# A change to a kernel

A Trainium2 kernel in raw Bass. Each change is traced through the code before it is run; then its result is given, and at the end why.

## The inputs

From the reference program:

~~~python
D_MODEL = 1024
BATCH = 1
SEQ = 256
DEPTH = 2
CHUNK = 64
QBLOCK = 128
HEAD_DIM = 64
N_GROUPS = 4
GROUP_HEADS = D_MODEL // (N_GROUPS * HEAD_DIM)
GROUP_WIDTH = GROUP_HEADS * HEAD_DIM
D_MIX = N_GROUPS * GROUP_WIDTH
IDX_HEADS = 8
IDX_DIM = 32
TOPK_MAX = 256
T5_BUCKETS = 32
T5_MAX_DIST = 128
Q_LORA = 192
KV_LORA = 128
MLA_NOPE = HEAD_DIM
MLA_ROPE = HEAD_DIM // 2
MLA_V = HEAD_DIM
ROPE_THETA = 10000.0
LEFT_CHUNKS = 8
MAX_REL = 256
N_EXPERTS = 64
TOP_K = 8
D_EXPERT = D_MODEL // 4
D_SHARED = D_EXPERT
ROUTED_SCALE = 2.5
ALPHA = (2 * DEPTH) ** 0.25
BETA = (8 * DEPTH) ** -0.25
LN_EPS = 1e-5
RMS_EPS = 1e-6
IN_SIZES = (3 * GROUP_WIDTH, GROUP_HEADS, 3 * GROUP_WIDTH, IDX_HEADS * IDX_DIM, IDX_DIM, IDX_HEADS,
            Q_LORA, KV_LORA, MLA_ROPE, 3 * GROUP_WIDTH)
IN_SPLITS = tuple(int(v) for v in np.cumsum(IN_SIZES)[:-1])
D_IN = sum(IN_SIZES)
kernel_name = 'hybrid_fox_dsa_mla_chunkband_moe_deepnorm'
_drawn_inputs = setup_inputs
def setup_inputs(seed: int = 0) -> dict:
    key = jax.random.key(seed)
    ks = jax.random.split(key, 20)
    def nrm(k, shape, scale):
        return jax.random.normal(k, shape, jnp.float32) * scale
    return {
        'x': nrm(ks[0], (BATCH, SEQ, D_MODEL), 1.0),
        'w_in': nrm(ks[1], (DEPTH, D_MODEL, D_IN), D_MODEL ** -0.5),
        'b_forget': jax.random.uniform(ks[2], (DEPTH, GROUP_HEADS), jnp.float32, 1.0, 4.0),
        'mla_q_norm': 1.0 + nrm(ks[3], (DEPTH, Q_LORA), 0.02),
        'mla_kv_norm': 1.0 + nrm(ks[4], (DEPTH, KV_LORA), 0.02),
        'w_mla_uq': nrm(ks[5], (DEPTH, Q_LORA, GROUP_HEADS * (MLA_NOPE + MLA_ROPE)), Q_LORA ** -0.5),
        'w_mla_ukv': nrm(ks[6], (DEPTH, KV_LORA, GROUP_HEADS * (MLA_NOPE + MLA_V)), KV_LORA ** -0.5),
        't5_rel_bias': nrm(ks[7], (T5_BUCKETS, GROUP_HEADS), 0.5),
        'chunk_rel_bias': nrm(ks[8], (DEPTH, GROUP_HEADS, 2 * MAX_REL + 1), 0.5),
        'w_out': nrm(ks[9], (DEPTH, D_MIX, D_MODEL), BETA * D_MIX ** -0.5),
        'ln1_g': 1.0 + nrm(ks[10], (DEPTH, D_MODEL), 0.02),
        'ln1_b': nrm(ks[11], (DEPTH, D_MODEL), 0.02),
        'w_router': nrm(ks[12], (DEPTH, D_MODEL, N_EXPERTS), D_MODEL ** -0.5),
        'router_bias': nrm(ks[13], (DEPTH, N_EXPERTS), 0.01),
        'w_exp_gu': nrm(ks[14], (DEPTH, N_EXPERTS, D_MODEL, 2 * D_EXPERT), D_MODEL ** -0.5),
        'w_exp_down': nrm(ks[15], (DEPTH, N_EXPERTS, D_EXPERT, D_MODEL), BETA * D_EXPERT ** -0.5),
        'w_sh_gu': nrm(ks[16], (DEPTH, D_MODEL, 2 * D_SHARED), D_MODEL ** -0.5),
        'w_sh_down': nrm(ks[17], (DEPTH, D_SHARED, D_MODEL), BETA * D_SHARED ** -0.5),
        'ln2_g': 1.0 + nrm(ks[18], (DEPTH, D_MODEL), 0.02),
        'ln2_b': nrm(ks[19], (DEPTH, D_MODEL), 0.02),
    }
def setup_inputs(seed=0):
    import zlib
    import numpy as np
    out = dict(_drawn_inputs(seed))
    spreads = {}
    factors = {'mla_q_norm': 8.0, 'mla_kv_norm': 8.0}
    for name, (base, spread) in spreads.items():
        noise = np.random.default_rng([zlib.crc32(name.encode()), seed]).standard_normal(out[name].shape)
        drawn = base * np.exp(spread * noise) if base else spread * noise
        out[name] = __import__('jax').numpy.asarray(drawn.astype(out[name].dtype))
    for name, factor in factors.items():
        out[name] = (out[name] * factor).astype(out[name].dtype)
    return out
~~~

## The kernel

This version passes the check below. Parts that the changes do not touch are left out, as marked.

~~~python
from contextlib import ExitStack
import concourse.bass as bass
from concourse import mybir
F32 = mybir.dt.float32
F32R = mybir.dt.float32r
ALU = mybir.AluOpType
ACT = mybir.ActivationFunctionType
AX_X = mybir.AxisListType.X
P = 128
BIG = -1e30
TAKEN = -3e38
LN_EPS = 1e-5
RMS_EPS = 1e-6
ROUTED_SCALE = 2.5
HANKEL = 384
def build(nc, x, w_in, b_forget, mla_q_norm, mla_kv_norm, w_mla_uq, w_mla_ukv, t5_rel_bias,
          chunk_rel_bias, w_out, ln1_g, ln1_b, w_router, router_bias, w_exp_gu, w_exp_down,
          w_sh_gu, w_sh_down, ln2_g, ln2_b, rope_tab, t5_onehot, ones_row, out):
    _, SEQ, D = x.shape
    DEPTH = w_in.shape[0]
    NE, FF = w_exp_gu.shape[1], w_exp_down.shape[2]
    NT = SEQ // P
    KC = D // P
    FC = FF // P
    NH = b_forget.shape[1]
# ... lines 26 to 34 left out
    ALPHA = float((2 * DEPTH) ** 0.25)
# ... lines 36 to 42 left out
    UNITS = [(IQ, 256), (IK, CKV - IK), (CKV, BAND - CKV), (FOX + 512, 256 + NH), (DSA, 256), (DSA + 256, 256),
             (DSA + 512, 256), (FOX, 256), (FOX + 256, 256), (BAND, 256), (BAND + 256, 256), (BAND + 512, 256)]
    LAST_JOB = [0, 2, 3, 5, 6, 7, 8, 9, 10, 11, 12, 13]
    NIN = len(UNITS)
    NOUT = D // 256
    NPRE = NIN + NOUT
    RING = 6
    SLOT_F = KC * (256 + NH)
    NX = NE + 1
    PAIRS = NE // 2
    def slot(k):
        return (k + RING - (NPRE + 3) % RING) % RING
    def fills(k):
        return sum(slot(j) == slot(k) for j in range(k))
    PER_SLOT = [fills(NPRE + 3 + s) + PAIRS for s in range(RING)]
    assert slot(NPRE + 3) == 0
    NJOBS, STEPS = 14, 8
    ctx = ExitStack()
    with ctx:
        at = [nc.sbuf_base + (-nc.sbuf_base) % 64]
        def sb(name, shape, dt=F32, where=None):
            cur = at if where is None else where
            size = 4
            for n in shape[1:]:
                size *= n
            t = nc.alloc_sbuf_tensor_at(name, shape, dt, offset=cur[0])
            cur[0] += size + (-size) % 32
            return t
        def sem(name):
            return ctx.enter_context(nc.semaphore(name))
        x_tok = sb("x_tok", [P, NT, D])
        x_hi = sb("x_hi", [P, KC, SEQ], F32R)
        x_lo = sb("x_lo", [P, KC, SEQ], F32R)
        t5_bias = sb("t5_bias", [P, 2, 2, SEQ])
        ln_g = sb("ln_g", [P, D])
        ln_b = sb("ln_b", [P, D])
        ident = sb("ident", [P, P])
        causal = sb("causal", [P, SEQ])
        block = sb("block", [P, SEQ])
# ... lines 82 to 95 left out
        stats = sb("stats", [P, NT, 2, 6])
        mean_var = sb("mean_var", [P, NT, 2])
        rstd = sb("rstd", [P, NT, 1])
        scores = sb("scores", [P, NT, NE])
# ... lines 100 to 104 left out
        t5_w = sb("t5_w", [32, NH])
        raw = sb("raw", [P, RING, SLOT_F])
        shared_base = at[0]
        gu_hi = sb("gu_hi", [P, 2, KC, 2 * FF], F32R)
        gu_lo = sb("gu_lo", [P, 2, KC, 2 * FF], F32R)
        dn_hi = sb("dn_hi", [P, 2, FC, D], F32R)
        dn_lo = sb("dn_lo", [P, 2, FC, D], F32R)
# ... lines 112 to 123 stand in the diff
        cq_t = sb("cq_t", [P, 2, SEQ], where=w)
        ckv_t = sb("ckv_t", [P, SEQ], where=w)
        band_bias = sb("band_bias", [P, 2, 2, SEQ], where=w)
# ... lines 127 to 142 left out
        row_sum = sb("row_sum", [P, 2, NH], where=w)
        row_inv = sb("row_inv", [P, 2, NH], where=w)
# ... lines 145 to 150 stand in the diff
        relu0 = sb("relu0", [P, IH, P], where=ew)
        hankel = sb("hankel", [P, NH, SEQ], where=ew)
        pw = list(w)
# ... lines 154 to 157 left out
        assert pw[0] <= w[0] and w[0] <= shared_end, (pw[0], w[0], shared_end)
        assert w[0] <= shared_end, (w[0], shared_end)
# ... lines 160 to 166 stand in the diff
        x_loaded = sem("x_loaded")
        consts_loaded = sem("consts_loaded")
        pool_step = sem("pool_step")
        consts_built = sem("consts_built")
# ... lines 171 to 178 stand in the diff
        PARAMS = 12
        PER = {}
        START = {}
        def layer_sem(name, n, start=0):
            s = sem(name)
            PER[s], START[s] = n, start
# ... lines 185 to 192 stand in the diff
        job_sb = layer_sem("job_sb", NJOBS)
        idx_ps = layer_sem("idx_ps", NT)
# ... lines 195 to 213 left out
        qk_ps = layer_sem("qk_ps", STEPS)
        max_ready = layer_sem("max_ready", STEPS)
        exp_done = layer_sem("exp_done", STEPS)
        probs_ready = layer_sem("probs_ready", STEPS)
        probs_t_ps = layer_sem("probs_t_ps", STEPS)
# ... lines 219 to 226 stand in the diff
        router_ps = layer_sem("router_ps", 1)
        scores_ready = layer_sem("scores_ready", 1)
# ... lines 229 to 232 left out
        gate_loaded = [layer_sem(f"gate_loaded{b}", 16 * (NE // 2 + 1 - b)) for b in range(2)]
        gu_done = layer_sem("gu_done", NX, 1)
# ... lines 235 to 241 stand in the diff
        def unit_loaded(layer, k, extra=0):
            s = slot(k)
            return raw_loaded[s], layer * (16 * PER_SLOT[s]) + extra + 16 * (fills(k) + 1)
        def slot_count(layer, n, s):
            before = PER_SLOT[s] - PAIRS
            if isinstance(n, int):
                return layer * (16 * PER_SLOT[s]) + 16 * before
            return layer * (16 * PER_SLOT[s]) + (n - s // 3 - 1) * 8 + 16 * (before + 1)
        def read(sp, layer, k):
# ... lines 251 to 257 stand in the diff
        def in_slot(k, n):
            return raw[:, slot(k), 0:KC * n].rearrange("p (c n) -> p c n", c=KC)
        def expert_units(e, s0):
            return [raw[:, s0 + u, 0:4 * 2 * FF].rearrange("p (c n) -> p c n", c=4) for u in range(2)] \
# ... lines 262 to 270 left out
        prog = ctx.enter_context(nc.Block())
        @prog.sync
# ... lines 273 to 280 stand in the diff
                for k in range(NPRE + 3):
                    if k < RING:
                        sp.wait_ge(split_done, done(layer, split_done, 0))
                    else:
                        read(sp, layer, k - RING)
                    if k < NIN:
                        n = UNITS[k][1]
                        sp.dma_start(in_slot(k, n), w_in_unit(layer, k)).then_inc(raw_loaded[slot(k)], 16)
                    elif k < NPRE:
                        c0 = 256 * (k - NIN)
                        sp.dma_start(in_slot(k, 256),
                                     w_out[layer, :, c0:c0 + 256].rearrange("(c p) n -> p c n", p=P))\
                            .then_inc(raw_loaded[slot(k)], 16)
                    else:
                        u = k - NPRE
                        sp.dma_start(expert_units(0, slot(NPRE))[u], expert_sources(w_sh_gu[layer], w_sh_down[layer])[u])\
                            .then_inc(raw_loaded[slot(k)], 16)
                for s in range(RING):
                    k = NPRE + 3 + s - RING
                    if k < NPRE:
                        read(sp, layer, k)
                    else:
                        sp.wait_ge(split_done, done(layer, split_done, k - NPRE + 1))
                    e = s // 3
# ... lines 305 to 311 stand in the diff
                    for s in range(RING):
                        sp.wait_ge(split_done, done(layer, split_done, pair * RING + (3 - RING + s + 1)))
                        e = s // 3
                        sp.dma_start(expert_units(0, 3 * e)[s % 3],
                                     expert_sources(w_exp_gu[layer, pair * 2 + e], w_exp_down[layer, pair * 2 + e])[s % 3])\
                            .then_inc(raw_loaded[s], 16)
            sp.wait_ge(x_next, done(DEPTH, x_next, 0))
            for t in range(NT):
                sp.dma_start(out[0, t * P:(t + 1) * P, :], x_tok[:, t, :]).then_inc(x_stored, 16)
            sp.wait_ge(x_stored, 16 * NT)
        @prog.gpsimd
        def _(pool):
            pool.memset(ident[:], 0.0).then_inc(pool_step, 1)
            pool.memset(causal[:], 0.0).then_inc(pool_step, 1)
            pool.memset(block[:], 0.0).then_inc(pool_step, 1)
            pool.memset(head_rows[:], 0.0).then_inc(pool_step, 1)
            pool.wait_ge(pool_step, 4)
            pool.affine_select(out=ident[:], in_=ident[:], compare_op=ALU.not_equal, fill=1.0, base=0,
                               pattern=[[-1, P]], channel_multiplier=1).then_inc(consts_built, 1)
            pool.affine_select(out=causal[:], in_=causal[:], compare_op=ALU.is_ge, fill=BIG, base=P,
                               pattern=[[-1, SEQ]], channel_multiplier=1).then_inc(consts_built, 1)
# ... lines 333 to 352 stand in the diff
                return last
            def rows(o, wt, c0, n):
                for t in range(NT):
                    for c in range(KC):
# ... lines 357 to 359 left out
            for s in (gu_done, down_done):
                pe.sem_inc(s, 1)
            with pe.Fori(0, DEPTH) as layer:
# ... lines 363 to 370 left out
                def project_t(j, k):
                    wt, o = unit(k), job(j)
                    columns(o[:, 0:SEQ], wt, 0, P)
                    columns(o[:, SEQ:2 * SEQ], wt, P, P).then_inc(job_ps, 1)
                def project_v(j, k):
                    wt, o = unit(k), job(j)
                    rows(o, wt, 0, GW).then_inc(job_ps, 1)
                def index_dots(t):
                    wd = P * (t + 1)
                    for h in range(IH):
                        r, i = h % 4, h // 4
                        last = nc.tensor.matmul(ps[:, r, i * wd:(i + 1) * wd],
# ... lines 383 to 390 stand in the diff
                columns(job(1)[0:IDM, 0:SEQ], wt, 0, IDM).then_inc(job_ps, 1)
                rows(job(2), wt, IDM, IH + QL).then_inc(job_ps, 1)
                wt = unit(2)
                rows(job(3), wt, 0, KVL + ROPE).then_inc(job_ps, 1)
                wt = unit(3)
                rows(job(4), wt, 0, GW).then_inc(job_ps, 1)
                columns(job(5)[0:NH, 0:SEQ], wt, GW, NH).then_inc(job_ps, 1)
# ... lines 398 to 451 left out
                def query_key(i):
                    g, _, t = PLAN[i]
                    if i >= 2:
                        pe.wait_ge(max_ready, done(layer, max_ready, i - 1))
                    o = qk_out(i, t)
                    for h in range(NH):
                        if g == "mla":
                            q, k = mq_t[:, h, t * P:(t + 1) * P], mk_t[:, h, 0:P * (t + 1)]
                        else:
                            r0, (qt, kt) = HD * (h % 2), qk_t[g]
                            q, k = qt[r0:r0 + HD, h // 2, t * P:(t + 1) * P], kt[r0:r0 + HD, h // 2, 0:P * (t + 1)]
                        last = nc.tensor.matmul(o[:, h % 2, h // 2, :], q, k, start=True, stop=True)
                    last.then_inc(qk_ps, 1)
# ... lines 465 to 474 left out
                def values(i):
# ... lines 476 to 479 left out
                    for h in range(NH):
                        r0 = HD * (h % 2)
                        for s in range(t + 1):
                            last = nc.tensor.matmul(ps[r0:r0 + HD, 6 + i % 2, (h // 2) * P:(h // 2 + 1) * P],
                                                    v_tok[g][:, s, h * HD:(h + 1) * HD],
                                                    probs_t[:, i % 2, s, 2 * (h % 2) + h // 2, :],
# ... lines 486 to 511 stand in the diff
                        last = nc.tensor.matmul(ps[:, 2, t * NE:(t + 1) * NE], x_t[:, c, t * P:(t + 1) * P],
                                                w_rt[:, c, :], start=(c == 0), stop=(c == KC - 1))
                last.then_inc(router_ps, 1)
                def gate_up(n, b):
                    for f in range(2 * FC):
                        o = ps[:, 2 * b + f // 2, SEQ * (f % 2):SEQ * (f % 2 + 1)]
                        for c in range(KC):
                            if f == 0 and c % 4 == 0:
                                pe.wait_ge(split_done, done(layer, split_done, n * 3 + (1 + c // 4)))
                            hi, lo = gu_hi[:, b, c, f * P:(f + 1) * P], gu_lo[:, b, c, f * P:(f + 1) * P]
# ... lines 522 to 525 left out
                def down(n, b):
                    pe.wait_ge(a_ready, done(layer, a_ready, n + 1))
                    pe.wait_ge(split_done, done(layer, split_done, n * 3 + 3))
# ... lines 529 to 550 left out
                        gate_up(n + 1, 1 - b)
                        down(n, b)
# ... lines 553 to 565 stand in the diff
                first = REL // 2 - (P - 1)
                for dst, src in (
# ... lines 568 to 577 left out
                        (ln_g[:], ln1_g[layer].partition_broadcast(P)),
                        (ln_b[:], ln1_b[layer].partition_broadcast(P))):
                    act.dma_start(dst, src).then_inc(params_loaded, 16)
                act.dma_start(gate_bc[:, 0, :], ones_row.partition_broadcast(P)).then_inc(gate_loaded[0], 16)
# ... lines 582 to 587 stand in the diff
                    last = nc.scalar.copy(ik_t[IDM * r:IDM * (r + 1), :], o[0:IDM, 0:SEQ])
                last.then_inc(job_sb, 1)
                o = bank(2)[:, 0:NT * (IH + QL)].rearrange("p (t n) -> p t n", t=NT)
                nc.scalar.mul(iw[:], o[:, :, 0:IH], float(IH ** -0.5 * IDM ** -0.5))
                nc.scalar.copy(cq_tok[:], o[:, :, IH:])
                for t in range(NT):
                    if t:
                        act.drain()
# ... lines 596 to 599 left out
                for t in range(NT):
                    act.drain()
                    last = nc.scalar.activation(square[:, 0:KVL], o[:, t, 0:KVL], ACT.Square, accum_out=sum_sq[:, t, 1:2])
                last.then_inc(job_sb, 1)
                act.wait_ge(var_ready, done(layer, var_ready, 1))
                nc.scalar.activation(rms[:], rms[:], ACT.Sqrt).then_inc(root_ready, 1)
                nc.scalar.copy(v_tok["fox"][:].rearrange("p t n -> p (t n)"), bank(4)).then_inc(job_sb, 1)
# ... lines 607 to 610 left out
                def relus(t, dst):
                    act.wait_ge(idx_ps, done(layer, idx_ps, 2 - t))
                    wd = P * (t + 1)
                    for r in range(4):
# ... lines 615 to 626 stand in the diff
                nc.scalar.activation(f_abs[:], f_abs[:], ACT.Ln).then_inc(f_log_ready, 1)
                act.wait_ge(latent_ps, done(layer, latent_ps, 1))
# ... lines 629 to 631 left out
                nc.scalar.mul(qk_t["fox"][0][:].rearrange("p a t -> p (a t)"), bank(9), HD ** -0.5).then_inc(job_sb, 1)
                nc.scalar.copy(qk_t["fox"][1][:].rearrange("p a t -> p (a t)"), bank(10)).then_inc(job_sb, 1)
# ... lines 634 to 641 left out
                nc.scalar.mul(qk_t["band"][0][:].rearrange("p a t -> p (a t)"), bank(11), HD ** -0.5).then_inc(job_sb, 1)
                act.wait_ge(mla_v_ps, done(layer, mla_v_ps, 1))
                nc.scalar.copy(v_tok["mla"][:].rearrange("p t n -> p (t n)"), ps[:, 0, :]).then_inc(mla_v_sb, 1)
                nc.scalar.copy(qk_t["band"][1][:].rearrange("p a t -> p (a t)"), bank(12)).then_inc(job_sb, 1)
# ... lines 646 to 651 left out
                nc.scalar.copy(v_tok["band"][:].rearrange("p t n -> p (t n)"), bank(13)).then_inc(job_sb, 1)
                for i in range(STEPS + 2):
# ... lines 654 to 671 left out
                    if i >= 2:
                        j = i - 2
                        _, place, t = PLAN[j]
# ... lines 675 to 688 stand in the diff
                    if u < 2:
                        dst = gu_hi[:, b, 4 * u:4 * u + 4, :].rearrange("p c n -> p (c n)")
# ... lines 691 to 698 stand in the diff
                last.then_inc(gates_t_sb, 1)
                act.wait_ge(gates_t_sb, done(layer, gates_t_sb, 1))
# ... lines 701 to 706 left out
                with act.Fori(0, PAIRS) as pair:
                    for b in range(2):
                        n = pair * 2 + b
                        act.wait_ge(gu_done, done(layer, gu_done, n))
                        for u in range(2):
                            split_hi(n + 1, u, 1 - b, 3 * b + u)
                        silus(n, b)
                        act.dma_start(gate_bc[:, 1 - b, :], gates_dram[pair * 2 + b].partition_broadcast(P))\
                            .then_inc(gate_loaded[1 - b], 16)
# ... lines 716 to 770 stand in the diff
                    .then_inc(var_ready, 1)
                dve.wait_ge(root_ready, done(layer, root_ready, 1))
                nc.vector.reciprocal(rms[:], rms[:])
                dve.drain()
# ... lines 775 to 780 left out
                def index_scores(t, relu):
# ... lines 782 to 784 left out
                    for h in range(1, IH):
                        dve.drain()
                        nc.vector.scalar_tensor_tensor(drop[t][:], relu[:, h, :], iw[:, t, h:h + 1], drop[t][:],
                                                       ALU.mult, ALU.add)
                    dve.drain()
                    nc.vector.memset(drop[t][0:CHUNK, wd - CHUNK:wd], BIG)
                def keep_top(t):
                    for _ in range(NSEL // 8):
                        dve.drain()
                        nc.vector.max(idx_top[:], drop[t][:])
                        dve.drain()
                        nc.vector.match_replace(drop[t][:], idx_top[:], drop[t][:], TAKEN)
                    dve.drain()
# ... lines 798 to 800 left out
                nc.vector.tensor_scalar(f_abs[:], f_abs[:], 1.0, None, ALU.add).then_inc(f_one_ready, 1)
                index_scores(0, relu0)
                dve.wait_ge(f_log_ready, done(layer, f_log_ready, 1))
                nc.vector.tensor_tensor_scan(decay[:], f_abs[:], f_neg[:], 0.0, ALU.add, ALU.subtract).then_inc(decay_ready, 1)
# ... lines 805 to 807 left out
                dve.drain()
                for t in range(NT):
                    wd = P * (t + 1)
                    for h in range(NH):
                        last = nc.vector.scalar_tensor_tensor(
# ... lines 813 to 818 stand in the diff
                dve.drain()
                for t in range(NT):
                    for i, (half, cs) in enumerate(((0, 0), (1, 1), (1, 0), (0, 1))):
                        nc.vector.tensor_tensor(rope_ab[:, i, t], rope_in[:, t, :, half * RH:(half + 1) * RH],
                                                rope_cs[:, t, cs:cs + 1, :].to_broadcast([P, NH + 1, RH]), ALU.mult)
                dve.drain()
# ... lines 825 to 835 left out
                for i in range(STEPS + 1):
                    if i < STEPS:
# ... lines 838 to 840 left out
                        src = qk_out(i, t)
                        lg = logits[:, i % 2, :, 0:wd]
                        dst = lg.rearrange("p (r h) s -> p r h s", r=2)
# ... lines 844 to 852 left out
                        dve.drain()
                        if g == "dsa":
                            nc.vector.tensor_tensor(lg, lg, drop[t][:].unsqueeze(1).to_broadcast([P, NH, wd]), ALU.add)
                            dve.drain()
                        nc.vector.tensor_reduce(neg_max[:, i % 2, :], lg, AX_X, ALU.max, negate=True).then_inc(max_ready, 1)
                    if i >= 1:
# ... lines 859 to 861 left out
                        nc.vector.reciprocal(row_inv[:, j % 2, :], row_sum[:, j % 2, :])
                        dve.drain()
# ... lines 864 to 871 stand in the diff
                    nc.vector.tensor_copy(x_t[:, 2 * b:2 * b + 2, :].rearrange("p c t -> p (c t)"), ps[:, 4 + b, :])
                    nc.vector.tensor_tensor(x_lo[:, 2 * b:2 * b + 2, :].rearrange("p c t -> p (c t)"), ps[:, 4 + b, :],
                                            x_hi[:, 2 * b:2 * b + 2, :].rearrange("p c t -> p (c t)"), ALU.subtract)\
                        .then_inc(xt2_sb, 1)
                dve.wait_ge(scores_ready, done(layer, scores_ready, 1))
                nc.vector.tensor_tensor(biased[:], scores[:], rt_bias[:].unsqueeze(1).to_broadcast([P, NT, NE]), ALU.add)
                dve.drain()
                for t in range(NT):
                    nc.vector.max(top8[:, t, :], biased[:, t, :])
                dve.drain()
                for t in range(NT):
                    nc.vector.match_replace(biased[:, t, :], top8[:, t, :], biased[:, t, :], TAKEN)
                dve.drain()
                nc.vector.tensor_scalar(biased[:], biased[:], TAKEN, None, ALU.is_equal)
                dve.drain()
                nc.vector.tensor_tensor(scores[:], scores[:], biased[:], ALU.mult)
                dve.drain()
                nc.vector.tensor_reduce(gate_sum[:, :, 0], scores[:], AX_X, ALU.add)
                dve.drain()
                nc.vector.reciprocal(gate_sum[:], gate_sum[:])
                dve.drain()
                for t in range(NT):
# ... lines 894 to 907 stand in the diff
                    nc.vector.tensor_tensor(gated[:], ps[:, 2 * b + 1, :].rearrange("p (c t) -> p c t", c=FC),
                                            gate_bc[:, b, :].unsqueeze(1).to_broadcast([P, FC, SEQ]), ALU.mult)
                    dve.drain()
                    dve.wait_ge(silu_done, done(layer, silu_done, n + 1))
                    nc.vector.tensor_tensor(gated[:], gated[:], silu[:], ALU.mult)
                    dve.drain()
                    dve.wait_ge(down_done, done(layer, down_done, n))
# ... lines 915 to 922 stand in the diff
                        for u in range(2):
                            split_lo(n + 1, u, 1 - b, 3 * b + u)
                        dve.wait_ge(gate_loaded[b], done(layer, gate_loaded[b], (pair + 1) * 16))
                        gate(n, b)
                        split_lo(n + 1, 2, 1 - b, 3 * b + 2)
                dve.wait_ge(gate_loaded[0], done(layer + 1, gate_loaded[0], 0))
# ... lines 929 to 935 stand in the diff
def _rope_table(seq, half):
# ... lines 937 to 941 left out
def _t5_onehot(buckets, seq, width):
# ... lines 943 to 945 left out
    half = buckets // 2
# ... lines 947 to 971 left out
~~~

## The check

Each version is built for the chip and then run in the instruction-level simulator with its race detector on. The run must end, and the outputs must be finite and agree with the reference within bounds. A version can fail by a data race, a semaphore race, a deadlock, NaN or inf, wrong values, a read of memory that it has not written, or a refusal by the build. The simulator fills memory that was never written with NaN and refuses most reads of bytes that still belong to an earlier tile. The race detector takes semaphore waits and drains, with what follows from them, as order. Queue order serves between TensorE's matmuls and transposes, except in the row-tile case below; on another engine it does not order a compute instruction's write after an earlier compute instruction's read, whatever the distance. It also counts as data races, when nothing orders them, two engines on one PSUM bank and 32-partition quadrant, reads included; two matmuls from different row tiles of one tiling mode into one bank and quadrant; and two Pool instructions in which different Q7 cores both read or both write the same 16 partitions, the cores being counted from each operand's start partition. A wait on an engine's compute instruction covers its earlier compute instructions. Most reads of SBUF or PSUM bytes last written under another tensor's name are refused, padding included.

## Change 1, to the kernel above

~~~diff
--- before.py
+++ after.py
@@ -112,12 +112,15 @@
         shared_end = at[0]
         assert shared_end <= nc.sbuf_usable_end, (shared_end, nc.sbuf_usable_end)
         w = [shared_base]
-        x_t = sb("x_t", [P, KC, SEQ], where=w)
-        mixed_t = sb("mixed_t", [P, KC, SEQ], where=w)
+        w2 = [shared_base + KC * 2 * FF * 4]
+        x_t = sb("x_t", [P, KC, SEQ], where=w2)
+        mixed_t = sb("mixed_t", [P, KC, SEQ], where=w2)
         iq_t = sb("iq_t", [P, 2, SEQ], where=w)
         ik_t = sb("ik_t", [P, SEQ], where=w)
         qk_t = {g: (sb(f"{g}_q_t", [P, 2, SEQ], where=w), sb(f"{g}_k_t", [P, 2, SEQ], where=w))
                 for g in ("fox", "dsa", "band")}
+        assert w[0] <= shared_base + KC * 2 * FF * 4
+        w = w2
         v_tok = {g: sb(f"{g}_v", [P, NT, GW], where=w) for g in ("fox", "dsa", "mla", "band")}
         mq_t = sb("mq_t", [MQ, NH, SEQ], where=w)
         mk_t = sb("mk_t", [MQ, NH, SEQ], where=w)
@@ -145,6 +148,7 @@
         idx_top = sb("idx_top", [P, 8], where=w)
         lw = list(w)
         logits = sb("logits", [P, 2, NH, SEQ], where=w)
+        t5_hankel = sb("t5_hankel", [P, NH, SEQ], where=list(lw))
         relu1 = sb("relu1", [P, IH, SEQ], where=lw)
         ew = list(w)
         probs = sb("probs", [P, 2, NH, SEQ], where=w)
@@ -160,7 +164,6 @@
         sw = [shared_base]
         t5_hot = sb("t5_hot", [32, HANKEL], where=sw)
         t5_row = sb("t5_row", [NH, HANKEL], where=sw)
-        assert sw[0] <= shared_base + KC * SEQ * 4
         ps = ctx.enter_context(nc.psum_tensor("ps", [P, 8, 512], F32))
         t5_dram = nc.dram_tensor("t5_by_distance", (NH, HANKEL), F32, kind="Internal").ap()
         gates_dram = nc.dram_tensor("gates_by_expert", (NE, SEQ), F32, kind="Internal").ap()
@@ -171,8 +174,9 @@
         t5_ps = sem("t5_ps")
         t5_sb = sem("t5_sb")
         t5_stored = sem("t5_stored")
-        t5_hankel = sem("t5_hankel")
+        t5_reloaded = sem("t5_reloaded")
         t5_ready = sem("t5_ready")
+        t5_loaded = sem("t5_loaded")
         raw_loaded = [sem(f"raw_loaded{s}") for s in range(RING)]
         params_loaded = sem("params_loaded")
         ln2_loaded = sem("ln2_loaded")
@@ -185,8 +189,9 @@
             return s
         split_done = layer_sem("split_done", 3 * NX, 1)
         hi_done = layer_sem("hi_done", 3 * NX)
-        var_ready = layer_sem("var_ready", 3)
-        root_ready = layer_sem("root_ready", 3)
+        var_ready = layer_sem("var_ready", 1 + 2 * NT)
+        root_ready = layer_sem("root_ready", 1 + 2 * NT)
+        band_ready = layer_sem("band_ready", 1)
         xt_ps = layer_sem("xt_ps", 4)
         xt_sb = layer_sem("xt_sb", 4)
         job_ps = layer_sem("job_ps", NJOBS)
@@ -219,8 +224,8 @@
         probs_t_sb = layer_sem("probs_t_sb", STEPS)
         pv_ps = layer_sem("pv_ps", STEPS)
         pv_sb = layer_sem("pv_sb", STEPS)
-        outproj_ps = layer_sem("outproj_ps", NOUT)
-        x_mid = layer_sem("x_mid", 1)
+        outproj_ps = layer_sem("outproj_ps", NOUT + 1)
+        x_mid = layer_sem("x_mid", NT)
         xt2_ps = layer_sem("xt2_ps", 4)
         x_hi_sb = layer_sem("x_hi_sb", 4)
         xt2_sb = layer_sem("xt2_sb", 4)
@@ -235,7 +240,7 @@
         silu_done = layer_sem("silu_done", NX)
         a_ready = layer_sem("a_ready", NX, 1)
         down_done = layer_sem("down_done", NX + 1, 1)
-        x_next = layer_sem("x_next", 1, 1)
+        x_next = layer_sem("x_next", NT, NT)
         x_stored = sem("x_stored")
         def done(layer, s, k):
             return layer * PER[s] + k + START[s]
@@ -251,7 +256,7 @@
             if k < NIN:
                 sp.wait_ge(job_ps, done(layer, job_ps, LAST_JOB[k] + 1))
             else:
-                sp.wait_ge(outproj_ps, done(layer, outproj_ps, k - NIN + 1))
+                sp.wait_ge(outproj_ps, done(layer, outproj_ps, k - NIN + 2))
         def w_in_unit(layer, k):
             c0, n = UNITS[k]
             return w_in[layer, :, c0:c0 + n].rearrange("(p c) n -> p c n", c=KC)
@@ -273,8 +278,6 @@
         def _(sp):
             for t in range(NT):
                 sp.dma_start(x_tok[:, t, :], x[0, t * P:(t + 1) * P, :]).then_inc(x_loaded, 16)
-            sp.dma_start(t5_hot[:], t5_onehot).then_inc(consts_loaded, 16)
-            sp.dma_start(t5_w[:], t5_rel_bias).then_inc(consts_loaded, 16)
             sp.dma_start(rope_cs[:], rope_tab.rearrange("(t p) a r -> p t a r", p=P)).then_inc(consts_loaded, 16)
             with sp.Fori(0, DEPTH) as layer:
                 sp.lower_ap_dma(w_in_unit(layer, 7))
@@ -305,7 +308,7 @@
                     sp.dma_start(expert_units(0, 3 * e)[s % 3],
                                  expert_sources(w_exp_gu[layer, e], w_exp_down[layer, e])[s % 3])\
                         .then_inc(raw_loaded[s], 16)
-                sp.wait_ge(x_mid, done(layer, x_mid, 1))
+                sp.wait_ge(x_mid, done(layer, x_mid, NT))
                 sp.dma_start(ln_g[:], ln2_g[layer].partition_broadcast(P)).then_inc(ln2_loaded, 16)
                 sp.dma_start(ln_b[:], ln2_b[layer].partition_broadcast(P)).then_inc(ln2_loaded, 16)
                 with sp.Fori(1, PAIRS) as pair:
@@ -333,20 +336,30 @@
             pool.memset(block[0:CHUNK, SEQ - CHUNK:SEQ], BIG).then_inc(consts_built, 1)
             pool.affine_select(out=head_rows[:], in_=head_rows[:], compare_op=ALU.not_equal, fill=1.0, base=0,
                                pattern=[[-1, NH], [0, P]], channel_multiplier=1).then_inc(consts_built, 1)
+            pool.wait_ge(t5_stored, 16)
+            pool.dma_start(t5_hankel[:], bass.AP(t5_dram.tensor, 0, [[1, P], [HANKEL, NH], [1, SEQ]])).then_inc(t5_reloaded, 16)
+            pool.wait_ge(t5_reloaded, 16)
+            pool.wait_ge(consts_built, 4)
+            for r in range(2):
+                for hp in range(2):
+                    last = pool.tensor_tensor(t5_bias[:, r, hp, :], t5_hankel[:, 2 * hp + r, ::-1], block[:], ALU.add)
+            last.then_inc(t5_ready, 1)
         @prog.tensor
         def _(pe):
+            pe.wait_ge(t5_loaded, 32)
+            nc.tensor.matmul(ps[0:NH, 7, 0:HANKEL], t5_w[:], t5_hot[:], start=True, stop=True).then_inc(t5_ps, 1)
             pe.wait_ge(consts_built, 4)
-            pe.wait_ge(consts_loaded, 48)
             pe.wait_ge(x_loaded, 16 * NT)
-            nc.tensor.matmul(ps[0:NH, 7, 0:HANKEL], t5_w[:], t5_hot[:], start=True, stop=True).then_inc(t5_ps, 1)
             pe.wait_ge(t5_sb, 1)
-            def transpose_x(bank, signal):
-                for b in range(4):
-                    for c in (2 * b, 2 * b + 1):
-                        for t in range(NT):
+            def transpose_x(layer, bank, tile_ready, before, signal):
+                for t in range(NT):
+                    pe.wait_ge(tile_ready, done(layer, tile_ready, before + t))
+                    for b in range(4):
+                        for c in (2 * b, 2 * b + 1):
                             o = SEQ * (c % 2) + P * t
                             last = nc.tensor.transpose(ps[:, bank + b, o:o + P], x_tok[:, t, c:D:KC], ident[:])
-                    last.then_inc(signal, 1)
+                        if t == NT - 1:
+                            last.then_inc(signal, 1)
             def columns(o, wt, c0, n):
                 for c in range(KC):
                     last = nc.tensor.matmul(o, wt[:, c, c0:c0 + n], x_t[:, c, :], start=(c == 0), stop=(c == KC - 1))
@@ -383,8 +396,7 @@
                                                 iq_t[IDM * r:IDM * (r + 1), i, t * P:(t + 1) * P],
                                                 ik_t[IDM * r:IDM * (r + 1), 0:wd], start=True, stop=True)
                     last.then_inc(idx_ps, 1)
-                pe.wait_ge(x_next, done(layer, x_next, 0))
-                transpose_x(0, xt_ps)
+                transpose_x(layer, 0, x_next, 1 - NT, xt_ps)
                 pe.wait_ge(xt_sb, done(layer, xt_sb, 4))
                 project_t(0, 0)
                 wt = unit(1)
@@ -486,26 +498,28 @@
                                                     start=(s == 0), stop=(s == t))
                     last.then_inc(pv_ps, 1)
                 query_key(0)
+                query_key(1)
                 for i in range(STEPS):
-                    if i + 1 < STEPS:
-                        query_key(i + 1)
+                    if i + 2 < STEPS:
+                        query_key(i + 2)
                     transpose_probs(i)
                     if i >= 1:
                         values(i - 1)
                 values(STEPS - 1)
                 pe.wait_ge(pv_sb, done(layer, pv_sb, STEPS))
-                for u in range(NOUT):
-                    s, n = unit_loaded(layer, NIN + u)
-                    pe.wait_ge(s, n)
-                    wt = in_slot(NIN + u, 256)
-                    for t in range(NT):
+                for t in range(NT):
+                    for u in range(NOUT):
+                        if t == 0:
+                            s, n = unit_loaded(layer, NIN + u)
+                            pe.wait_ge(s, n)
+                        wt = in_slot(NIN + u, 256)
                         for c in range(KC):
                             last = nc.tensor.matmul(ps[:, 2 * t + u // 2, 256 * (u % 2):256 * (u % 2 + 1)],
                                                     mixed_t[:, c, t * P:(t + 1) * P], wt[:, c, :],
                                                     start=(c == 0), stop=(c == KC - 1))
-                    last.then_inc(outproj_ps, 1)
-                pe.wait_ge(x_mid, done(layer, x_mid, 1))
-                transpose_x(4, xt2_ps)
+                        if t == 1 or u == NOUT - 1:
+                            last.then_inc(outproj_ps, 1)
+                transpose_x(layer, 4, x_mid, 1, xt2_ps)
                 pe.wait_ge(xt2_sb, done(layer, xt2_sb, 4))
                 for t in range(NT):
                     for c in range(KC):
@@ -553,13 +567,12 @@
                 down(NE, 0)
         @prog.scalar
         def _(act):
+            act.dma_start(t5_hot[:], t5_onehot).then_inc(t5_loaded, 16)
+            act.dma_start(t5_w[:], t5_rel_bias).then_inc(t5_loaded, 16)
             act.wait_ge(t5_ps, 1)
             nc.scalar.copy(t5_row[:], ps[0:NH, 7, 0:HANKEL]).then_inc(t5_sb, 1)
             act.wait_ge(t5_sb, 1)
             act.dma_start(t5_dram, t5_row[:]).then_inc(t5_stored, 16)
-            act.wait_ge(t5_stored, 16)
-            act.dma_start(hankel[:], bass.AP(t5_dram.tensor, 0, [[1, P], [HANKEL, NH], [1, SEQ]])).then_inc(t5_hankel, 16)
-            act.wait_ge(t5_ready, 1)
             with act.Fori(0, DEPTH) as layer:
                 act.wait_ge(x_next, done(layer, x_next, 0))
                 REL = chunk_rel_bias.shape[2]
@@ -582,6 +595,7 @@
                 def bank(j):
                     act.wait_ge(job_ps, done(layer, job_ps, j + 1))
                     return ps[:, 4 + j % 4, :]
+                act.wait_ge(t5_stored, 16)
                 nc.scalar.copy(iq_t[:].rearrange("p a t -> p (a t)"), bank(0)).then_inc(job_sb, 1)
                 o = bank(1)
                 for r in range(4):
@@ -615,12 +629,13 @@
                         last = nc.scalar.activation(dst[:, r:IH:4, :], ps[:, r, 0:2 * wd].rearrange("p (i s) -> p i s", i=2),
                                                     ACT.Relu)
                     last.then_inc(relu_sb, 1)
+                act.wait_ge(t5_ready, 1)
                 relus(1, relu1)
                 nc.scalar.mul(qk_t["dsa"][0][:].rearrange("p a t -> p (a t)"), bank(6), HD ** -0.5).then_inc(job_sb, 1)
                 nc.scalar.copy(qk_t["dsa"][1][:].rearrange("p a t -> p (a t)"), bank(7)).then_inc(job_sb, 1)
                 act.drain()
                 nc.scalar.activation(f_abs[:], f_abs[:], ACT.Exp, scale=-1.0).then_inc(f_exp_ready, 1)
-                act.wait_ge(t5_ready, layer + 2)
+                act.wait_ge(band_ready, done(layer, band_ready, 1))
                 relus(0, relu0)
                 nc.scalar.copy(v_tok["dsa"][:].rearrange("p t n -> p (t n)"), bank(8)).then_inc(job_sb, 1)
                 act.wait_ge(f_one_ready, done(layer, f_one_ready, 1))
@@ -675,14 +690,6 @@
                         act.wait_ge(pv_ps, done(layer, pv_ps, j + 1))
                         nc.scalar.copy(mixed_t[:, 2 * place:2 * place + 2, t * P:(t + 1) * P],
                                        ps[:, 6 + j % 2, 0:2 * P].rearrange("p (a q) -> p a q", a=2)).then_inc(pv_sb, 1)
-                act.wait_ge(var_ready, done(layer, var_ready, 2))
-                nc.scalar.activation(rstd[:], rstd[:], ACT.Sqrt).then_inc(root_ready, 1)
-                for b in range(4):
-                    act.wait_ge(xt2_ps, done(layer, xt2_ps, b + 1))
-                    nc.scalar.copy(x_hi[:, 2 * b:2 * b + 2, :].rearrange("p c t -> p (c t)"), ps[:, 4 + b, :]).then_inc(x_hi_sb, 1)
-                act.wait_ge(router_ps, done(layer, router_ps, 1))
-                nc.scalar.activation(scores[:].rearrange("p t n -> p (t n)"), ps[:, 2, 0:NT * NE], ACT.Sigmoid)\
-                    .then_inc(scores_ready, 1)
                 def split_hi(n, u, b, s):
                     act.wait_ge(raw_loaded[s], slot_count(layer, n, s))
                     src = raw[:, s, 0:2048]
@@ -691,8 +698,18 @@
                     else:
                         dst = dn_hi[:, b].rearrange("p c n -> p (c n)")
                     nc.scalar.copy(dst, src).then_inc(hi_done, 1)
-                for u in range(3):
+                for u in range(2):
                     split_hi(0, u, 0, slot(NPRE + u))
+                for t in range(NT):
+                    act.wait_ge(var_ready, done(layer, var_ready, 2 + t))
+                    nc.scalar.activation(rstd[:, t, :], rstd[:, t, :], ACT.Sqrt).then_inc(root_ready, 1)
+                for b in range(4):
+                    act.wait_ge(xt2_ps, done(layer, xt2_ps, b + 1))
+                    nc.scalar.copy(x_hi[:, 2 * b:2 * b + 2, :].rearrange("p c t -> p (c t)"), ps[:, 4 + b, :]).then_inc(x_hi_sb, 1)
+                act.wait_ge(router_ps, done(layer, router_ps, 1))
+                nc.scalar.activation(scores[:].rearrange("p t n -> p (t n)"), ps[:, 2, 0:NT * NE], ACT.Sigmoid)\
+                    .then_inc(scores_ready, 1)
+                split_hi(0, 2, 0, slot(NPRE + 2))
                 act.wait_ge(gates_t_ps, done(layer, gates_t_ps, 1))
                 for t in range(NT):
                     last = nc.scalar.copy(gates_t[:, t * P:(t + 1) * P], ps[t * NE:(t + 1) * NE, 3, 0:P])
@@ -716,55 +733,43 @@
                         act.wait_ge(down_done, done(layer, down_done, n + 1))
                         split_hi(n + 1, 2, 1 - b, 3 * b + 2)
                 silus(NE, 0)
-                act.wait_ge(var_ready, done(layer, var_ready, 3))
-                nc.scalar.activation(rstd[:], rstd[:], ACT.Sqrt).then_inc(root_ready, 1)
+                for t in range(NT):
+                    act.wait_ge(var_ready, done(layer, var_ready, 4 + t))
+                    nc.scalar.activation(rstd[:, t, :], rstd[:, t, :], ACT.Sqrt).then_inc(root_ready, 1)
         @prog.vector
         def _(dve):
             nc.vector.memset(zeros[:].bitcast(F32), 0.0)
             dve.wait_ge(consts_built, 4)
-            dve.wait_ge(t5_hankel, 16)
-            def reversed_bias(dst, signal):
-                for r in range(2):
-                    for hp in range(2):
-                        nc.vector.tensor_tensor(dst[:, r, hp, :], hankel[:, 2 * hp + r, ::-1], block[:], ALU.add)\
-                            .then_inc(signal, 1) if (r, hp) == (1, 1) else \
-                            nc.vector.tensor_tensor(dst[:, r, hp, :], hankel[:, 2 * hp + r, ::-1], block[:], ALU.add)
-            reversed_bias(t5_bias, t5_ready)
-            def layer_norm(layer, base, signal):
-                for t in range(NT):
-                    nc.vector.scalar_tensor_tensor(x_tok[:, t, :], x_tok[:, t, :], ALPHA,
-                                                   ps[:, base + 2 * t:base + 2 * t + 2, :].rearrange("p a n -> p (a n)"),
-                                                   ALU.mult, ALU.add)
-                dve.drain()
-                for t in range(NT):
-                    for half in range(2):
-                        nc.vector.bn_stats(stats[:, t, half, :], x_tok[:, t, half * 512:(half + 1) * 512])
-                dve.drain()
-                for t in range(NT):
-                    nc.vector.bn_aggr(mean_var[:, t, :], stats[:, t, :, :])
-                dve.drain()
-                nc.vector.tensor_scalar(rstd[:], mean_var[:, :, 1:2], LN_EPS, None, ALU.add).then_inc(var_ready, 1)
-                dve.wait_ge(root_ready, done(layer, root_ready, 2 if signal is x_mid else 3))
-                nc.vector.reciprocal(rstd[:], rstd[:])
-                dve.drain()
-                for t in range(NT):
-                    nc.vector.tensor_scalar(x_tok[:, t, :], x_tok[:, t, :], mean_var[:, t, 0:1], rstd[:, t, :],
-                                            ALU.subtract, ALU.mult)
-                dve.drain()
-                for t in range(NT):
-                    nc.vector.tensor_tensor(x_tok[:, t, :], x_tok[:, t, :], ln_g[:], ALU.mult)
-                dve.drain()
-                for t in range(NT):
-                    last = nc.vector.tensor_tensor(x_tok[:, t, :], x_tok[:, t, :], ln_b[:], ALU.add)
-                last.then_inc(signal, 1)
+            def layer_norm(layer, t, base, signal, roots):
+                xt = x_tok[:, t, :]
+                nc.vector.scalar_tensor_tensor(xt, xt, ALPHA, ps[:, base + 2 * t:base + 2 * t + 2, :].rearrange("p a n -> p (a n)"),
+                                               ALU.mult, ALU.add)
+                dve.drain()
+                for half in range(2):
+                    nc.vector.bn_stats(stats[:, t, half, :], x_tok[:, t, half * 512:(half + 1) * 512])
+                dve.drain()
+                nc.vector.bn_aggr(mean_var[:, t, :], stats[:, t, :, :])
+                dve.drain()
+                nc.vector.tensor_scalar(rstd[:, t, :], mean_var[:, t, 1:2], LN_EPS, None, ALU.add).then_inc(var_ready, 1)
+                dve.wait_ge(root_ready, done(layer, root_ready, roots))
+                nc.vector.reciprocal(rstd[:, t, :], rstd[:, t, :])
+                dve.drain()
+                nc.vector.tensor_scalar(xt, xt, mean_var[:, t, 0:1], rstd[:, t, :], ALU.subtract, ALU.mult)
+                dve.drain()
+                nc.vector.tensor_tensor(xt, xt, ln_g[:], ALU.mult)
+                dve.drain()
+                nc.vector.tensor_tensor(xt, xt, ln_b[:], ALU.add).then_inc(signal, 1)
             for s in (split_done, a_ready, x_next):
-                dve.sem_inc(s, 1)
+                dve.sem_inc(s, START[s])
             with dve.Fori(0, DEPTH) as layer:
                 for b in range(4):
                     dve.wait_ge(xt_ps, done(layer, xt_ps, b + 1))
                     nc.vector.tensor_copy(x_t[:, 2 * b:2 * b + 2, :].rearrange("p c t -> p (c t)"), ps[:, b, :]).then_inc(xt_sb, 1)
                 dve.wait_ge(params_loaded, (layer + 1) * 16 * PARAMS)
-                reversed_bias(band_bias, t5_ready)
+                for r in range(2):
+                    for hp in range(2):
+                        last = nc.vector.tensor_tensor(band_bias[:, r, hp, :], hankel[:, 2 * hp + r, ::-1], block[:], ALU.add)
+                last.then_inc(band_ready, 1)
                 dve.wait_ge(job_sb, done(layer, job_sb, 4))
                 nc.vector.tensor_scalar(rms[:, :, 0:1], sum_sq[:, :, 0:1], 1.0 / QL, RMS_EPS, ALU.mult, ALU.add)
                 nc.vector.tensor_scalar(rms[:, :, 1:2], sum_sq[:, :, 1:2], 1.0 / KVL, RMS_EPS, ALU.mult, ALU.add)\
@@ -813,6 +818,7 @@
                             fox_bias[t][:, 2 * (h % 2) + h // 2, :], ps[:, 2 + h % 2, (h // 2) * SEQ:(h // 2) * SEQ + wd],
                             decay_q[:, t, h:h + 1], causal[:, SEQ - wd:SEQ], ALU.subtract, ALU.add)
                 last.then_inc(fox_bias_ready, 1)
+                dve.wait_ge(consts_loaded, 16)
                 dve.wait_ge(mla_q_sb, done(layer, mla_q_sb, 1))
                 nc.vector.tensor_copy(rope_in[:, :, 0:NH, :], mq_tok[:, :, :, NOPE:MQ])
                 nc.vector.tensor_copy(rope_in[:, :, NH, :], ckv_tok[:, :, KVL:KVL + ROPE])
@@ -864,8 +870,19 @@
                         pr = probs[:, j % 2, :, 0:wd]
                         nc.vector.tensor_tensor(pr, pr, row_inv[:, j % 2, :].unsqueeze(2).to_broadcast([P, NH, wd]),
                                                 ALU.mult).then_inc(probs_ready, 1)
-                dve.wait_ge(outproj_ps, done(layer, outproj_ps, NOUT))
-                layer_norm(layer, 0, x_mid)
+                def split_lo(n, u, b, s):
+                    dve.wait_ge(hi_done, done(layer, hi_done, n * 3 + (u + 1)))
+                    src = raw[:, s, 0:2048]
+                    if u < 2:
+                        hi, lo = (v[:, b, 4 * u:4 * u + 4, :].rearrange("p c n -> p (c n)") for v in (gu_hi, gu_lo))
+                    else:
+                        hi, lo = (v[:, b].rearrange("p c n -> p (c n)") for v in (dn_hi, dn_lo))
+                    nc.vector.tensor_tensor(lo, src, hi, ALU.subtract).then_inc(split_done, 1)
+                for u in range(2):
+                    split_lo(0, u, 0, slot(NPRE + u))
+                for t in range(NT):
+                    dve.wait_ge(outproj_ps, done(layer, outproj_ps, 1 + NOUT * t))
+                    layer_norm(layer, t, 0, x_mid, 2 + t)
                 for b in range(4):
                     dve.wait_ge(xt2_ps, done(layer, xt2_ps, b + 1))
                     dve.wait_ge(x_hi_sb, done(layer, x_hi_sb, b + 1))
@@ -894,14 +911,6 @@
                     last = nc.vector.tensor_scalar(scores[:, t, :], scores[:, t, :], gate_sum[:, t, :], ROUTED_SCALE,
                                                    ALU.mult, ALU.mult)
                 last.then_inc(gates_ready, 1)
-                def split_lo(n, u, b, s):
-                    dve.wait_ge(hi_done, done(layer, hi_done, n * 3 + (u + 1)))
-                    src = raw[:, s, 0:2048]
-                    if u < 2:
-                        hi, lo = (v[:, b, 4 * u:4 * u + 4, :].rearrange("p c n -> p (c n)") for v in (gu_hi, gu_lo))
-                    else:
-                        hi, lo = (v[:, b].rearrange("p c n -> p (c n)") for v in (dn_hi, dn_lo))
-                    nc.vector.tensor_tensor(lo, src, hi, ALU.subtract).then_inc(split_done, 1)
                 def gate(n, b):
                     dve.wait_ge(a_ready, done(layer, a_ready, n))
                     dve.wait_ge(gu_done, done(layer, gu_done, n + 1))
@@ -915,8 +924,7 @@
                     nc.vector.tensor_copy(a_hi[:, b], gated[:])
                     dve.drain()
                     nc.vector.tensor_tensor(a_lo[:, b], gated[:], a_hi[:, b], ALU.subtract).then_inc(a_ready, 1)
-                for u in range(3):
-                    split_lo(0, u, 0, slot(NPRE + u))
+                split_lo(0, 2, 0, slot(NPRE + 2))
                 with dve.Fori(0, PAIRS) as pair:
                     for b in range(2):
                         n = pair * 2 + b
@@ -929,7 +937,8 @@
                 gate(NE, 0)
                 dve.wait_ge(down_done, done(layer, down_done, NX + 1))
                 dve.wait_ge(ln2_loaded, (layer + 1) * 32)
-                layer_norm(layer, 4, x_next)
+                for t in range(NT):
+                    layer_norm(layer, t, 4, x_next, 4 + t)
 _INS = ["x", "w_in", "b_forget", "mla_q_norm", "mla_kv_norm", "w_mla_uq", "w_mla_ukv", "t5_rel_bias",
         "chunk_rel_bias", "w_out", "ln1_g", "ln1_b", "w_router", "router_bias", "w_exp_gu", "w_exp_down",
         "w_sh_gu", "w_sh_down", "ln2_g", "ln2_b"]
~~~

### Trace

**Step 1: the hunks in order.**
- Layout: `x_t`, `mixed_t` and all after `qk_t` move to a cursor at `shared_base + KC*2*FF*4`; `iq_t`, `ik_t`, `qk_t` now start at the base.
- New tensor `t5_hankel` at the start of `logits`; the assert on `sw` goes.
- Semaphores: `t5_reloaded`, `t5_loaded`, `band_ready` are new; `var_ready`/`root_ready` PER 5, `outproj_ps` 5, `x_mid` 2, `x_next` 2 with start 2.
- `read` waits `k - NIN + 2`; SP drops two T5 loads and waits `x_mid` at NT.
- Pool reloads T5 and builds `t5_bias`.
- PE: T5 matmul first, `transpose_x` tile by tile, `query_key` two ahead, output projection with t outside.
- ACT: T5 loads, waits on `t5_stored`, `t5_ready`, `band_ready`; two `split_hi` earlier; square roots per tile.
- DVE: layer norm per tile, two `split_lo` earlier, `band_bias` inline, a `consts_loaded` wait.

**Step 2: layout in bytes from `shared_base`.** `gu_hi` takes 2·8·512·4 = 32768, so half b=0 is 0..16384. `iq_t` 0..2048, `ik_t` ..3072, six q/k tensors of 2048 ..15360; the new assert 15360 <= 16384 holds. Then `x_t` 16384..24576, `mixed_t` ..32768, four `v_tok` ..40960, `mq_t` ..45056, `mk_t` ..49152. `gu_lo[:, 0]` is 32768..49152. The old start of `v_tok` was 31744, so what follows moves by 1024. `shared_end` is 98304. Lines 127 to 142 and 154 to 157 are left out, so the total against the retained assert cannot be formed.

**Step 3: do the early splits hit live data?** `split_hi(0, 0..1)` writes 0..16384: only index and q/k tensors. It follows ACT's `act.wait_ge(pv_ps, done(layer, pv_ps, j + 1))` for j=7, and PE issues all `query_key` and `index_dots` before that matmul, so the wait covers those reads. `split_lo(0, 0..1)` writes exactly `v_tok`, `mq_t`, `mk_t`; it waits `hi_done`, which follows the same `pv_ps` wait. `x_t` and `mixed_t`, still needed by the router and output projection, lie in `gu_hi[:, 1]`. That half is first written by `split_hi(1, u, 1, ...)`, after ACT has waited `router_ps` and `gates_t_ps`. The third split, into `dn_hi`, stays after `router_ps`.

**Step 4: can raw data for these splits arrive?** Units 16 and 17 wait `read` of units 10 and 11, thus `job_ps` 12+1 and 13+1, both before attention. Unit 18 waits `outproj_ps` at 2. Outputs 12 to 15 occupy four slots of six and wait only units 6 to 9, so PE's t=0 pass gets all four without needing any release. Slot 3 is next refilled after `split_done` 1, so ACT's exact slot count is not overrun while the split reads.

**Step 5: `outproj_ps`.** With t=0 only u=3 increments: 1. With t=1, u=0..3 give 2..5. DVE waits 1 and 5; SP releases unit u at u+2, its t=1 matmul. The total is 5, equal to PER. Banks: t=0 uses 0 and 1, t=1 uses 2 and 3, so DVE's norm of tile 0 reads 0 and 1 while PE writes 2 and 3. Transposes then go to 4..7 while DVE reads 2 and 3; banks 6 and 7 were evacuated under `pv_sb` STEPS.

**Step 6: `x_next` and `x_mid`.** DVE adds 2 at the start. PE waits `2*layer - 1 + t + 2`: layer 0 gives 1, 2; layer 1 gives 3, 4, the two norms of layer 0. ACT waits 2, then 4; SP finally waits 6 = 2+2+2. `x_mid` waits are 1, 2, then 3, 4; SP waits 2, 4 before overwriting `ln_g`. In layer 1 the tile 0 transpose writes banks 0..3 while DVE reads 6 and 7. Earlier readers of 0..3 are `gate` and `silus`, finished before the norm through `silu_done`. `xt_ps` rises only at t=1, when each bank is complete.

**Step 7: square roots.** `var_ready` per layer: latent norm 1, middle 2 and 3, final 4 and 5. ACT waits 1, `2 + t`, `4 + t`; DVE passes `2 + t` and `4 + t` as `roots`. Counts carry by 5. Within a norm, each write-read pair has a drain or the ACT round trip between; tile 1 uses its own slices. ACT's two splits before the first square root need nothing from the norm, and DVE's `split_lo` waits need just those splits, so there is no cycle.

**Step 8: T5 start.** `t5_hot` 0..1536 and `t5_row` 1536..3072 now lie under `iq_t` and `ik_t`. PE waits `t5_loaded` 32; ACT waits `t5_ps`, stores, and waits `t5_stored` 16 before the `iq_t` copy. The reads of both are over by then. The old `x_t` overlap is gone. Bank 7 is read before `t5_sb`, on which PE waits.

**Step 9: Pool's part.** The DMA follows `t5_stored` and its greatest index is 127 + 3·384 + 255 = 1534, inside 1536. Pool waits `t5_reloaded` 16 and `consts_built` 4 for `block`. Operands are SBUF, FP32, all from partition 0, so each Q7 core stays with its own 16 partitions. The GPSIMD page lists TENSOR_TENSOR on this engine; about a reversed read there the Trainium skill does not say, though it is an ordinary element step.
Who orders DVE's reads of `t5_bias`, and the overwrite of `t5_hankel`? `relu1` and `logits` share its bytes. ACT has `act.wait_ge(t5_ready, 1)` before `relus(1, relu1)`, and its `relu_sb` increment leads to DVE's index scores, whose wait is in left-out lines but which must consume `relu1`. `logits` and the bias add come later on DVE.

**Step 10: `hankel` and `rope_cs`.** `hankel` is now filled only by the layer's parameter load, and DVE waits all 12 before reading. It lies in `probs`; ACT's `band_ready` wait at `layer + 1` precedes any exponential. `rope_cs` is the sole contributor to `consts_loaded`, and DVE waits 16 before the rope products.

**Step 11: attention two ahead.** `query_key(2)` waits `max_ready` 1, so step 0's logits have left PSUM; i=3 waits 2; i=7 waits 6. Does DVE need PE's delayed transpose? Max of step i+1 needs `qk_ps` i+2, issued at PE trip i-1, and probabilities of step i follow it; transpose(i) waits those. ACT's exponential of step 2 needs transpose(0), which PE issues after `query_key(2)` but which needs neither step 2's max nor its exponential. No circle appears. One thing stays open: readiness of step 2's q/k formerly also followed from transpose(0); its explicit waits and PLAN are in left-out lines, so nothing is concluded against it.

**Step 12: forecast.** No printed line shows a fault. The riskiest new access is the early `gu_lo[:, 0]` write over values and MLA keys, closed by ACT's last `pv_ps` wait through `hi_done`. Remaining doubt: the unseen space total, and q/k readiness for the earlier `query_key(2)`. The version is expected to pass.

Verdict before the run: it passes the check (chance of passing: 79 in 100).

### Result

The version passed the check.

## Why change 1 passed

A near version failed with a data race:

~~~text
RaceCondition: Single-core race (core 0)
WRITE(iq_t_87) without proper synchronization with prior op READ(t5_row_136) that updates t5_stored to 16, but this WRITE only waited on t5_stored >= 0. The prior op is SDMA packets on HWDGE queue of Activation (qActDynamicHW) engines 0,1,2,3 (#2 on engine 0).
Prior Instruction I-1607 : ACT DMACopy wait:S[t5_sb]>=1 out=[dt.float32@t5_by_distance_set:[[384, 4], [1, 384]]] in=[dt.float32@t5_row_136_set:[[384, 4], [1, 384]]] queue=qActDynamicHW mode=Copy oob_is_err=True cce_op=AluOpType.bypass single_packet=False ant_dge_precooked=True  update:S[t5_stored]+=16
[cut]
~~~

From that version to this one:

~~~diff
--- before.py
+++ after.py
@@ -596,4 +596,5 @@
                     act.wait_ge(job_ps, done(layer, job_ps, j + 1))
                     return ps[:, 4 + j % 4, :]
+                act.wait_ge(t5_stored, 16)
                 nc.scalar.copy(iq_t[:].rearrange("p a t -> p (a t)"), bank(0)).then_inc(job_sb, 1)
                 o = bank(1)
~~~

The new layout puts `iq_t` at the shared base, bytes 0 to 2048, and `ik_t` at 2048 to 3072. `t5_row` holds bytes 1536 to 3072 on partitions 0 to 3, and ACT's DMA into `t5_dram` reads it asynchronously. ACT's start block no longer waits for that store, and the first ACT write over these bytes is `nc.scalar.copy(iq_t[:]...)`. `act.wait_ge(t5_stored, 16)` just before it keeps it right.

The near version lacks only that line. Its message names the pair: READ of `t5_row` by the DMA, I-1607, against the write of `iq_t`, which "only waited on t5_stored >= 0". Pool also waits for `t5_stored`, but ACT takes that order from `act.wait_ge(t5_ready, 1)` only later.

In the earlier kernel `x_t` covered these bytes, and ACT waited for `t5_stored` right after issuing the store; DVE waited for `t5_hankel` before writing `x_t`.

The rule is the DMA page's: only the full semaphore count shows that a DMA is done; issue on ACT's queue does not. The message applies it. What the near version would do on a chip is not run.

The trace in hindsight. The forecast was right. Step 8 decided it: it placed `t5_hot` and `t5_row` under `iq_t` and `ik_t` and cited the `t5_stored` wait ahead of the `iq_t` copy. No conclusion of a step is false, but step 10's words "precedes any exponential" are too wide: ACT runs `ACT.Exp` on `f_abs` before its `band_ready` wait, and only the later exponentials, those into `probs`, matter for `hankel`. Step 12 ranked the early `gu_lo[:, 0]` write as riskiest; the near run shows a break at the `iq_t` copy instead, which step 8 had closed. The pass settles, for the simulator, the space total of step 2 and the readiness of `query_key(2)` in step 11. Steps resting on left-out lines include step 9 for DVE's wait on `relu1`, step 10 for `hankel` being filled by the parameter load, step 11 for the exponential's need of transpose(0).

To carry over. When a layout change puts a new tensor over a startup buffer that a DMA still reads, and the change also removes the issuing engine's wait for that DMA, check that the first writer of those bytes waits for the DMA's full semaphore count, or for a signal issued behind such a wait.
